# Attention value products evacuated in pairs through both halves of the `po` PSUM buffer

A Trainium2 kernel in raw Bass, reviewed for correctness before it was run.

## The reference

~~~python
import jax, jax.numpy as jnp
from jax import lax
import numpy as np
D_MODEL = 1024
BATCH = 1
SEQ = 256
DEPTH = 2
CHUNK = 64
HEAD_DIM = 64
N_Q_HEADS = D_MODEL // HEAD_DIM
GQA_GROUP = 8
N_KV_HEADS = N_Q_HEADS // GQA_GROUP
WINDOW = 128
WIN_CHUNKS = WINDOW // CHUNK
ROPE_THETA = 10000.0
CONV_CHANNELS = D_MODEL
CONV_WIDTH = 31
D_FF = 2816
FFN_CONV_WIDTH = 3
EPS = 1e-5
NEG_INF = -1e30
ATTN_W = N_Q_HEADS * HEAD_DIM
KV_W = N_KV_HEADS * HEAD_DIM
IN_PROJ = ATTN_W + 2 * KV_W + 2 * CONV_CHANNELS + 2 * D_MODEL
SPLITS = (ATTN_W, ATTN_W + KV_W, ATTN_W + 2 * KV_W, ATTN_W + 2 * KV_W + 2 * CONV_CHANNELS)
kernel_name = 'hybrid_swa_sink_conformer_conv_convffn'
def rmsnorm(x, g):
    xf = x.astype(jnp.float32)
    y = xf * lax.rsqrt(jnp.mean(xf * xf, axis=-1, keepdims=True) + EPS)
    return (y * g.astype(jnp.float32)).astype(x.dtype)
def layernorm(x, g, b):
    xf = x.astype(jnp.float32)
    mu = jnp.mean(xf, axis=-1, keepdims=True)
    xc = xf - mu
    y = xc * lax.rsqrt(jnp.mean(xc * xc, axis=-1, keepdims=True) + EPS)
    return (y * g.astype(jnp.float32) + b.astype(jnp.float32)).astype(x.dtype)
def rope_tables(positions):
    inv_freq = ROPE_THETA ** (-jnp.arange(0, HEAD_DIM, 2, dtype=jnp.float32) / HEAD_DIM)
    ang = positions.astype(jnp.float32)[..., None] * inv_freq
    return jnp.cos(ang), jnp.sin(ang)
def apply_rope(t, cos, sin):
    tf = t.astype(jnp.float32)
    t1, t2 = jnp.split(tf, 2, axis=-1)
    c = cos[:, :, None, :]
    s = sin[:, :, None, :]
    return jnp.concatenate([t1 * c - t2 * s, t2 * c + t1 * s], axis=-1).astype(t.dtype)
def causal_dwconv(x, w, b):
    k = w.shape[0]
    y = lax.conv_general_dilated(
        x, w[:, None, :].astype(x.dtype), window_strides=(1,), padding=[(k - 1, 0)],
        dimension_numbers=('NWC', 'WIO', 'NWC'), feature_group_count=x.shape[-1])
    return y + b
def _shift_chunks(t, o):
    if o == 0:
        return t
    pad = jnp.zeros_like(t[:, :o])
    return jnp.concatenate([pad, t[:, :-o]], axis=1)
def sliding_window_sink_attention(q, k, v, sinks):
    B, S = q.shape[0], q.shape[1]
    n_chunks = S // CHUNK
    offsets = list(range(WIN_CHUNKS - 1, -1, -1))
    qc = q.reshape(B, n_chunks, CHUNK, N_KV_HEADS, GQA_GROUP, HEAD_DIM)
    kc = k.reshape(B, n_chunks, CHUNK, N_KV_HEADS, HEAD_DIM)
    vc = v.reshape(B, n_chunks, CHUNK, N_KV_HEADS, HEAD_DIM)
    kb = jnp.concatenate([_shift_chunks(kc, o) for o in offsets], axis=2)
    vb = jnp.concatenate([_shift_chunks(vc, o) for o in offsets], axis=2)
    scale = HEAD_DIM ** -0.5
    s = jnp.einsum('bcqkgd,bcjkd->bckgqj', qc, kb).astype(jnp.float32) * scale
    key_chunk_off = jnp.repeat(jnp.array(offsets, dtype=jnp.int32), CHUNK)
    valid = (jnp.arange(n_chunks, dtype=jnp.int32)[:, None] - key_chunk_off[None, :]) >= 0
    s = jnp.where(valid[None, :, None, None, None, :], s, NEG_INF)
    sink = sinks.astype(jnp.float32).reshape(N_KV_HEADS, GQA_GROUP)[None, None, :, :, None, None]
    m = jnp.maximum(jnp.max(s, axis=-1, keepdims=True), sink)
    p = jnp.exp(s - m)
    denom = jnp.sum(p, axis=-1, keepdims=True) + jnp.exp(sink - m)
    probs = (p / denom).astype(v.dtype)
    o = jnp.einsum('bckgqj,bcjkd->bcqkgd', probs, vb)
    return o.reshape(B, S, ATTN_W)
def setup_inputs(seed: int = 0) -> dict:
    key = jax.random.key(seed)
    ks = jax.random.split(key, 20)
    f32 = jnp.float32
    def nrm(k, shape, scale):
        return jax.random.normal(k, shape, f32) * scale
    x = jax.random.normal(ks[0], (BATCH, SEQ, D_MODEL), f32)
    stream_offset = jax.random.randint(ks[1], (BATCH,), 0, 64, dtype=jnp.int32) * CHUNK
    positions = stream_offset[:, None] + jnp.arange(SEQ, dtype=jnp.int32)[None, :]
    return {
        'x': x,
        'positions': positions,
        'attn_norm_g': 1.0 + nrm(ks[2], (DEPTH, D_MODEL), 0.02),
        'w_in': nrm(ks[3], (DEPTH, D_MODEL, IN_PROJ), D_MODEL ** -0.5),
        'attn_sinks': nrm(ks[4], (DEPTH, N_Q_HEADS), 0.5),
        'w_attn_o': nrm(ks[5], (DEPTH, ATTN_W, D_MODEL), ATTN_W ** -0.5),
        'conv_dw_w': nrm(ks[6], (DEPTH, CONV_WIDTH, CONV_CHANNELS), CONV_WIDTH ** -0.5),
        'conv_dw_b': nrm(ks[7], (DEPTH, CONV_CHANNELS), 0.02),
        'conv_ln_g': 1.0 + nrm(ks[8], (DEPTH, CONV_CHANNELS), 0.02),
        'conv_ln_b': nrm(ks[9], (DEPTH, CONV_CHANNELS), 0.02),
        'w_conv_o': nrm(ks[10], (DEPTH, CONV_CHANNELS, D_MODEL), CONV_CHANNELS ** -0.5),
        'w_out': nrm(ks[11], (DEPTH, D_MODEL, D_MODEL), D_MODEL ** -0.5),
        'ffn_norm_g': 1.0 + nrm(ks[12], (DEPTH, D_MODEL), 0.02),
        'w_ffn_up': nrm(ks[13], (DEPTH, D_MODEL, 2 * D_FF), D_MODEL ** -0.5),
        'ffn_dw_w': nrm(ks[14], (DEPTH, FFN_CONV_WIDTH, 2 * D_FF), FFN_CONV_WIDTH ** -0.5),
        'ffn_dw_b': nrm(ks[15], (DEPTH, 2 * D_FF), 0.02),
        'w_ffn_down': nrm(ks[16], (DEPTH, D_FF, D_MODEL), D_FF ** -0.5),
        'final_norm_g': 1.0 + nrm(ks[17], (D_MODEL,), 0.02),
    }
def reference(x, positions, attn_norm_g, w_in, attn_sinks, w_attn_o, conv_dw_w, conv_dw_b,
              conv_ln_g, conv_ln_b, w_conv_o, w_out, ffn_norm_g, w_ffn_up, ffn_dw_w,
              ffn_dw_b, w_ffn_down, final_norm_g):
    B, S = x.shape[0], x.shape[1]
    cos, sin = rope_tables(positions)
    for l in range(DEPTH):
        h = rmsnorm(x, attn_norm_g[l])
        proj = h @ w_in[l]
        q, k, v, conv_in, gate_logits = jnp.split(proj, SPLITS, axis=-1)
        q = apply_rope(q.reshape(B, S, N_Q_HEADS, HEAD_DIM), cos, sin)
        k = apply_rope(k.reshape(B, S, N_KV_HEADS, HEAD_DIM), cos, sin)
        v = v.reshape(B, S, N_KV_HEADS, HEAD_DIM)
        y_attn = sliding_window_sink_attention(q, k, v, attn_sinks[l]) @ w_attn_o[l]
        ca, cb = jnp.split(conv_in, 2, axis=-1)
        u = ca * jax.nn.sigmoid(cb)
        u = causal_dwconv(u, conv_dw_w[l], conv_dw_b[l])
        u = jax.nn.silu(layernorm(u, conv_ln_g[l], conv_ln_b[l]))
        y_conv = u @ w_conv_o[l]
        g_attn, g_conv = jnp.split(gate_logits, 2, axis=-1)
        merged = jax.nn.sigmoid(g_attn) * y_attn + jax.nn.sigmoid(g_conv) * y_conv
        x = x + merged @ w_out[l]
        h = rmsnorm(x, ffn_norm_g[l])
        up = causal_dwconv(h @ w_ffn_up[l], ffn_dw_w[l], ffn_dw_b[l])
        gt, val = jnp.split(up, 2, axis=-1)
        x = x + (jax.nn.silu(gt) * val) @ w_ffn_down[l]
    return rmsnorm(x, final_norm_g)
_drawn_inputs = setup_inputs
def setup_inputs(seed=0):
    import zlib
    import numpy as np
    out = dict(_drawn_inputs(seed))
    spreads = {}
    factors = {'attn_norm_g': 4.548,
     'attn_sinks': 8.0,
     'conv_dw_b': 2.673,
     'conv_ln_g': 4.945,
     'conv_ln_b': 5.633,
     'ffn_norm_g': 2.891,
     'ffn_dw_b': 2.8,
     'final_norm_g': 2.871}
    for name, (base, spread) in spreads.items():
        noise = np.random.default_rng([zlib.crc32(name.encode()), seed]).standard_normal(out[name].shape)
        drawn = base * np.exp(spread * noise) if base else spread * noise
        out[name] = __import__('jax').numpy.asarray(drawn.astype(out[name].dtype))
    for name, factor in factors.items():
        out[name] = (out[name] * factor).astype(out[name].dtype)
    return out
~~~

## The kernel before

This version passed the check below.

Parts that the change does not touch are left out, as marked.

~~~python
import concourse.bass as bass
from concourse import mybir
from contextlib import ExitStack
DEPTH, D_MODEL, SEQ = 2, 1024, 256
CHUNK, HEAD_DIM, N_HEADS, N_KV = 64, 64, 16, 2
CONV_WIDTH, D_FF = 31, 2816
THETA, EPS = 10000.0, 1e-5
P = 128
NT = D_MODEL // P
T = SEQ
FT = D_FF // P
N_CHUNKS = SEQ // CHUNK
N_PAIRS = N_HEADS // 2
GROUPS = N_CHUNKS * N_KV
GROUP_PAIRS = N_PAIRS // N_KV
BLOCKS = 16
UNIT = BLOCKS * P
RING = 3
U_GLU, U_KV, U_Q, U_GATE = 0, 8, 9, 13
U_AO, U_CO, U_OUT, U_FFN = 21, 25, 29, 33
FFN_STEPS = FT // 2
UNITS = U_FFN + 3 * FFN_STEPS
PIECES = 4
PIECE = UNIT // PIECES
UNSCALED = RING
PIECE_LOADS = ((0, 1, 2, 2), (0, 0, 2, 2), (0, 0, 0, 0))
WARMUPS = 13
QUARTER = P // 4
USES = UNITS // RING
DOWN_BANKS, DOWN_PAIRS = (2, 0, 1, 2, 0, 1, 2, 1), (0, 0, 0, 1, 1, 2, 2, 3)
WIDE = 3
PA_G, PA_CB, PA_LG, PA_LB, PA_FG = 0, 8, 16, 24, 32
PA_CW = 40
PA_SINK = PA_CW + NT * CONV_WIDTH
PA_FW = PA_SINK + N_PAIRS
NPAR = PA_FW + 2 * FT * 4
C_FREQ, C_EPS, C_HALFPI, C_GAIN, C_ID = 0, 1, 2, 4, 20
NCONST, NEARLY = 148, 20
TAPS = CONV_WIDTH
CONV_PAIRS, POOL_TILE, LAST_TILE = ((0, 1), (3, 4), (5, 6)), 2, 7
FIRST_TAPS = (TAPS + 1) // 2
CONV_STEPS = TAPS * len(CONV_PAIRS) + FIRST_TAPS
CONV_BOUNDS = ((37, 42, 47, 51, 51), (39, 45, 51, 55, 59))
CONV_DONE = (2 * TAPS, 4 * TAPS, 6 * TAPS, 2 * CONV_STEPS)
PRODUCT_BUFFERS = 3
PRODUCT_UNITS = (7, 8, 9, 10, 11, 12, 14, 16, 17, 18, 19, 20, 21, 22)
PRODUCTS = (TAPS + 1) // 2
ADDITIONS = PRODUCTS - 1
assert len(PRODUCT_UNITS) == PRODUCTS - 2
ROUNDING = 1.5 * 2.0 ** 23
PI_BELOW = 3.1415925
ANGLE_SCALES = (2 ** 20, 2 ** 10, 1)
TABLE_STEPS = 3 + 5 * len(ANGLE_SCALES)
# ... lines 54 to 61 left out
def hybrid_encoder(nc, x_in, pos_in, const_in, par_in, gf_in, w_in, y_out):
    f32, f32r, i32 = mybir.dt.float32, mybir.dt.float32r, mybir.dt.int32
    ALU, ACT, AX = mybir.AluOpType, mybir.ActivationFunctionType, mybir.AxisListType
    ctx = ExitStack()
    with ctx:
        def sb(name, shape, dt=f32):
            return ctx.enter_context(nc.sbuf_tensor(name, shape, dt))
        def pb(name):
            return ctx.enter_context(nc.psum_tensor(name, [P, 2, T], f32))
        def sem(name):
            return ctx.enter_context(nc.semaphore(name))
# ... lines 73 to 98 left out
        kr = sb("kr", [P, N_KV, T])
        vwin = sb("vwin", [P, N_CHUNKS, P])
        probs = [sb(f"probs{i}", [P, GROUP_PAIRS, P]) for i in range(2)]
        probsT = [sb(f"probsT{i}", [P, GROUP_PAIRS, P]) for i in range(2)]
        top = sb("top", [P, GROUPS, GROUP_PAIRS, 2])
        less_top = sb("less_top", [P, GROUPS, GROUP_PAIRS, 2])
        mass = sb("mass", [P, GROUPS, GROUP_PAIRS, 2])
        whole, rstd = sb("whole", [P, GROUPS, GROUP_PAIRS]), sb("rstd", [P, T])
        rope_a = gate[:, 1, 4:6, :]
        f_both = [both[:, n, :, :] for both in (o_both, h_both) for n in range(NT)]
# ... lines 109 to 114 left out
        four = ctx.enter_context(nc.psum_tensor("four", [P, 4, 2, T], f32))
        pu = [four[:, s, :, :] for s in range(RING)]
        ps = [pb(f"ps{i}") for i in range(2)]
        pt, po, pc = pb("pt"), four[:, 3, :, :], pb("pc")
        banks = [four[:, 2:4, :, :], four[:, 0:2, :, :]]
        sums, lows = [pair[:, :, 0, :] for pair in banks], [pair[:, :, 1, :] for pair in banks]
        low_copies = [kr, kvraw]
        co_out = [sums[i % 2] if i < WIDE else four[:, 0, :, :] for i in range(4)]
        down = [ps[0], ps[1], pt, pc]
        four_rows = [four[:, n, :, :].rearrange("p a t -> p (a t)") for n in range(4)]
        down_rows = [four_rows[n] for n in (2, 0, 3, 1)]
        up, parts = [ps[0], ps[1]], [pt, pc]
        x_rows = gate[:, 0, :, :].rearrange("p n t -> p (n t)").rearrange("p (a c) -> p a c", a=2)
        gains = gate[:, 1, 0:4, :].rearrange("p (b n) t -> p b (n t)", b=2)
        square_rows = [tile[:, :, :].rearrange("p a t -> p (a t)") for tile in (kvraw, kr, vwin, probs[0])]
        row_sums, row_parts = sb("row_sums", [P, 4]), sb("row_parts", [P, 2])
        row_logs, row_roots = sb("row_logs", [P, 2]), sb("row_roots", [P, 2])
        angles = ps[0][:, 0, :]
        swish = [pt, pc]
        fold = [h32[:, n, :] for n in range(2)]
        outputs = po[:, 0, :].rearrange("p (b t) -> p b t", b=GROUP_PAIRS)
        raw_in = [sem(f"raw_in{s}") for s in range(RING)]
        piece_in = [[sem(f"piece_in{s}_{p}") for p in range(PIECES)] for s in range(RING)]
        hi_ready = [sem(f"hi_ready{s}") for s in range(RING)]
        lo_ready = [sem(f"lo_ready{s}") for s in range(RING)]
        unit_done = [sem(f"unit_done{s}") for s in range(RING)]
        x_in_s = [sem(f"x_in{p}") for p in range(NT // 2)]
        c_in, matrices_in, pos_s, gf_in_s = sem("const_in"), sem("matrices_in"), sem("pos_in"), sem("gf_in")
        par_in_s = [sem(f"par_in{l}") for l in range(DEPTH)]
        x_copied, folded = sem("x_copied"), sem("folded")
        squares_added = sem("squares_added")
        copied, x_kept, glu_scaled, abs_ready = sem("copied"), sem("x_kept"), sem("glu_scaled"), sem("abs_ready")
        first_added, half_low = sem("first_added"), sem("half_low")
        setup, table, act_table = sem("setup"), sem("table"), sem("act_table")
        par_ready, pad_zero = sem("par_ready"), sem("pad_zero")
        quarters_done, quarters_kept = sem("quarters_done"), sem("quarters_kept")
        up_low, up_sum = sem("up_low"), sem("up_sum")
        x_moved, rows_turned, rows_added = sem("x_moved"), sem("rows_turned"), sem("rows_added")
        row_sum, row_part, row_log, row_root = sem("row_sum"), sem("row_part"), sem("row_log"), sem("row_root")
# ... lines 154 to 160 left out
        s_done, mx_step, exp_done, den_step, p_ready = sem("s_done"), sem("mx_step"), sem("exp_done"), sem("den_step"), sem("p_ready")
        tr_done, pt_ready, pv_done, oh_ready, ol_ready = sem("tr_done"), sem("pt_ready"), sem("pv_done"), sem("oh_ready"), sem("ol_ready")
        xc_ready, t_ready, silu_ready, uh_ready, ul_ready = sem("xc_ready"), sem("t_ready"), sem("silu_ready"), sem("uh_ready"), sem("ul_ready")
        gate_ready, m_step = sem("gate_ready"), sem("m_step")
# ... lines 165 to 195 left out
        def _(sp):
            def load_unit(s, at):
                sp.dma_start(raw[s][:, :], w_in[at, :, :].rearrange("a p n -> p (a n)")).then_inc(raw_in[s], 16)
            def load_pieces(s, first, last):
                at = slice(first * PIECE, last * PIECE)
                sp.dma_start(raw[s][:, at], w_in[s:s + 1, :, at].rearrange("a p n -> p (a n)")).then_inc(piece_in[s][first], 16)
            def load_x(first, last):
                at = slice(2 * first, 2 * last)
                sp.dma_start(x[:, at, :], x_in[:, at, :]).then_inc(x_in_s[first], 16)
            load_x(0, 1)
            load_pieces(0, 0, 1)
# ... lines 207 to 228 left out
        def _(pool):
# ... lines 230 to 232 left out
            def split_low(s, n):
                pool.wait_ge(hi_ready[s], hi_count(n))
                nc.gpsimd.tensor_tensor(wlo[s][:, :], raw[s][:, :], whi[s][:, :].bitcast(f32), ALU.subtract).then_inc(lo_ready[s], 1)
            def split_low_in_halves():
                pool.wait_ge(hi_ready[0], hi_count(1))
                for at, ready in ((slice(0, UNIT // 2), half_low), (slice(UNIT // 2, UNIT), lo_ready[0])):
                    nc.gpsimd.tensor_tensor(wlo[0][:, at], raw[0][:, at], whi[0][:, at].bitcast(f32), ALU.subtract).then_inc(ready, 1)
            def add_products(l, n):
                pool.wait_ge(tap_products, l * PRODUCTS + n + 2)
# ... lines 242 to 251 left out
            for s in range(RING):
                for p in range(PIECES):
                    at = slice(p * PIECE, (p + 1) * PIECE)
                    pool.wait_ge(hi_ready[s], p + 1)
                    nc.gpsimd.tensor_tensor(wlo[s][:, at], raw[s][:, at], whi[s][:, at].bitcast(f32), ALU.subtract).then_inc(lo_ready[s], 1)
            for l in range(DEPTH):
                for r in range(1, U_FFN // RING):
# ... lines 259 to 274 left out
        def _(act):
            A = nc.scalar.activation
            act.dma_start(const[:, 0:NEARLY], const_in[:, 0:NEARLY]).then_inc(c_in, 16)
            def split_high(l, s, n):
                act.wait_ge(raw_in[s], (l * USES + n) * 16)
                act.wait_ge(unit_done[s], l * USES + n)
                A(whi[s][:, :], raw[s][:, :], ACT.Copy).then_inc(hi_ready[s], 1)
            def next_high(l, u):
                if u + RING < UNITS:
# ... lines 284 to 307 left out
            def high_piece(s, p):
                at = slice(p * PIECE, (p + 1) * PIECE)
                act.wait_ge(piece_in[s][PIECE_LOADS[s][p]], 16)
                A(whi[s][:, at], raw[s][:, at], ACT.Copy).then_inc(hi_ready[s], 1)
            def load_roots():
                act.preload_act_table_set("natural_log_exp_and_others")
# ... lines 314 to 318 left out
            def keep_quarters(bank, n):
                act.wait_ge(quarters_done, n)
                A(mean_parts, bank, ACT.Copy).then_inc(quarters_kept, 1)
            def gained_high(l, p, src):
                for t in (2 * p, 2 * p + 1):
# ... lines 324 to 326 left out
            def high_pair(high, ready, before, p, src):
                act.wait_ge(h32_ready, before + 2 * p + 2)
                A(high[:, 2 * p:2 * p + 2, :], src, ACT.Copy).then_inc(ready, 1)
            def square(p):
                A(po[:, :, :] if p == 0 else sq[:, 2 * p:2 * p + 2, :], x[:, 2 * p:2 * p + 2, :], ACT.Square).then_inc(sq_ready, 1)
            load_roots()
            act.wait_ge(c_in, 16)
# ... lines 334 to 356 left out
            for l in range(DEPTH):
                par = par_all[:, l * NPAR:(l + 1) * NPAR]
                for i in range(NT):
# ... lines 360 to 367 left out
                    if i == 1:
# ... lines 369 to 373 left out
                        taps = par[:, PA_CW:PA_CW + NT * CONV_WIDTH]
                        A(taps, taps, ACT.Copy, scale=0.5).then_inc(par_ready, 1)
                    if i > 1:
                        next_high(l, u)
                    if i == 3 and l == 0:
                        act.dma_start(par_all[:, NPAR:2 * NPAR], par_in[:, NPAR:2 * NPAR]).then_inc(par_in_s[1], 16)
                    if i == 2:
                        for pairs in (top, less_top):
                            for g in range(N_KV):
                                sinks = par[:, PA_SINK + GROUP_PAIRS * g:PA_SINK + GROUP_PAIRS * (g + 1)]
                                both = sinks.unsqueeze(1).to_broadcast([P, N_CHUNKS // 2, GROUP_PAIRS])
                                even, swapped = [pairs[:, N_CHUNKS * g + parity:N_CHUNKS * (g + 1):2, :, 1] for parity in range(2)]
                                A(even, both, ACT.Copy)
                                A(swapped[0:64], both[64:128], ACT.Copy)
                                A(swapped[64:128], both[0:64], ACT.Copy).then_inc(par_ready, 1)
                def swap_halves(n, src, tiles, scale):
                    if n:
                        act.wait_ge(rope_done, l * 10 + 2 * n)
                    for block in range(4):
                        rows, other = slice(32 * block, 32 * block + 32), slice(32 * (block ^ 1), 32 * (block ^ 1) + 32)
                        last = A(pt[rows, 0:tiles, :], src[other], ACT.Copy, scale=scale if block % 2 else -scale)
                    last.then_inc(rot_done, 1)
                if l == 0:
# ... lines 397 to 404 left out
                if l == 0:
                    next_high(l, u)
                swap_halves(0, pu[u % RING][:, 0:1, :], 1, HEAD_DIM ** -0.5)
                A(kvraw[:, 1, :], pu[u % RING][:, 1, :], ACT.Copy).then_inc(kv_raw, 1)
                if l > 0:
                    next_high(l, u)
                for i in range(4):
                    u = U_Q + i
                    act.wait_ge(unit_done[u % RING], finished(l, u))
                    if l == 0:
                        next_high(l, u)
                    swap_halves(1 + i, pu[u % RING][:, :, :], 2, 1.0)
                    if i == 1:
                        act.wait_ge(vt_done, l + 1)
                        A(vwin[0:CHUNK, 0, :], po[0:CHUNK, 0, 0:P], ACT.Copy).then_inc(v_ready, 1)
                        A(vwin[:, 1:N_CHUNKS, :], po[:, :, :].rearrange("p a (b t) -> p (a b) t", t=P)[:, 1:N_CHUNKS, :], ACT.Copy).then_inc(v_ready, 1)
                    if l > 0:
                        next_high(l, u)
                def evict_transposed(n):
                    act.wait_ge(tr_done, l * GROUPS + n + 1)
                    A(probsT[n % 2][:, :, :], pt[:, :, :].rearrange("p a (b t) -> p (a b) t", t=P), ACT.Copy).then_inc(pt_ready, 1)
                def high_of_o(n):
                    c, g = n % N_CHUNKS, n // N_CHUNKS
                    act.wait_ge(pv_done, l * GROUPS + n + 1)
                    A(oh[:, 4 * g:4 * g + 4, CHUNK * c:CHUNK * c + CHUNK], outputs, ACT.Copy).then_inc(oh_ready, 1)
                def exps(n):
                    keys = CHUNK if n % N_CHUNKS == 0 else P
                    g = n // N_CHUNKS
                    act.wait_ge(mx_step, (l * GROUPS + n) * 3 + 3)
                    scores = ps[n % 2][:, :, :].rearrange("p a (b t) -> p (a b) t", t=P)
                    A(mass[:, n, :, 0], mass[:, n, :, 0], ACT.Exp)
                    for j in range(GROUP_PAIRS):
                        last = A(probs[n % 2][:, j, 0:keys], scores[:, j, 0:keys], ACT.Exp,
                                 bias=less_top[:, n, j, 0:1], accum_out=mass[:, n, j, 1:2])
                    last.then_inc(exp_done, 1)
                def probabilities(n):
                    keys = CHUNK if n % N_CHUNKS == 0 else P
                    act.wait_ge(den_step, (l * GROUPS + n) * 2 + 2)
                    for j in range(GROUP_PAIRS):
                        pr = probs[n % 2][:, j, 0:keys]
                        last = A(pr, pr, ACT.Copy, scale=whole[:, n, j:j + 1])
                    last.then_inc(p_ready, 1)
                for i in range(NT):
                    u = U_GATE + i
                    if i >= 1:
                        evict_transposed(i - 1)
                    if l > 0 or i > 1:
                        exps(i)
                    elif i == 0:
                        exps(0)
                        exps(1)
                    if i >= 2:
                        high_of_o(i - 2)
                    probabilities(i)
                    if i == 4:
                        act.wait_ge(rope_done, l * 10 + 10)
                    act.wait_ge(unit_done[u % RING], finished(l, u))
                    A(gate[:, :, i, :], pu[u % RING][:, :, :], ACT.Tanh, scale=0.5).then_inc(gate_ready, 1)
                    next_high(l, u)
                evict_transposed(GROUPS - 1)
                high_of_o(GROUPS - 2)
                high_of_o(GROUPS - 1)
                keep_quarters(ps[0][:, 1, :], l * 1 + 1)
                next_high(l, U_AO)
                for p in range(NT // 2):
                    act.wait_ge(xc_ready, l * 4 + p + 1)
                    A(pc[:, :, :] if p == 0 else sq[:, 2 * p:2 * p + 2, :], cv[:, 2 * p:2 * p + 2, :], ACT.Square).then_inc(sq_ready, 1)
                next_high(l, U_AO + 1)
                load_roots()
                inverse_root(ps[1][:, 0, :], l * 4 + 3, l * 3 + 2, ps[1][:, 1, :])
# ... lines 475 to 485 left out
                def keep_low(i, u):
                    act.wait_ge(unit_done[u % RING], finished(l, u))
                    A(low_copies[i % 2][:, :, :], lows[i % 2], ACT.Copy).then_inc(up_low, 1)
                for i in range(4):
                    if i < WIDE:
                        keep_low(i, U_CO + i)
                    act.wait_ge(m_step, l * 12 + 4 + 2 * i + 2)
                    A(hh[:, 2 * i:2 * i + 2, :], co_out[i], ACT.Copy, scale=0.5).then_inc(hh_ready, 1)
                    next_high(l, U_CO + i)
                if l == DEPTH - 1:
                    act.dma_start(gate[:, 1, 0:4, :].rearrange("p n t -> p (n t)"), gf_in.partition_broadcast(P)).then_inc(gf_in_s, 16)
                for i in range(4):
# ... lines 498 to 500 left out
                    for t in (2 * i, 2 * i + 1):
                        last = A(uh[:, t, :], y[:, t % 2, :], ACT.Copy, scale=par[:, PA_FG + t:PA_FG + t + 1])
                    last.then_inc(uh_ready, 1)
                    next_high(l, U_OUT + i)
# ... lines 505 to 516 left out
                def hidden_high(i):
                    act.wait_ge(f_ready, k0 + i + 1)
                    A(f_both[i][:, 0, :], parts[i % 2][:, 1, :], ACT.Copy).then_inc(fh_ready, 1)
                for i in range(FT):
                    keep_low(i, U_FFN + i)
# ... lines 522 to 530 left out
                def next_input(p):
                    act.wait_ge(x_ready, l * 8 + 4 + p + 1)
                    A(po[:, :, :] if p == 0 else sq[:, 2 * p:2 * p + 2, :], down[p][:, :, :], ACT.Square).then_inc(sq_ready, 1)
                    gained_high(l + 1, p, down[p][:, :, :])
                def move_quarters(i):
# ... lines 536 to 573 left out
            act.wait_ge(y_gained, 1)
            A(y_rows[:, 3, :], down_rows[3], ACT.Copy, scale=row_roots[:, 1:2]).then_inc(y_last, 1)
            act.wait_ge(y_last, 1)
            act.dma_start(y_out[:, 3, :], y_rows[:, 3, :]).then_inc(y_out_s, 16)
        @block.vector
        def _(dve):
            V = nc.vector
            V.memset(vwin[CHUNK:P, 0, :], 0.0).then_inc(setup, 1)
            done = [0]
            def step(instruction):
# ... lines 584 to 599 left out
            def normalise(l):
                dve.wait_ge(rstd_ready, l * 3 + 1)
                def low(p):
                    dve.wait_ge(hh_ready, l * 8 + p + 1)
                    V.tensor_tensor(hl[:, 2 * p:2 * p + 2, :], down[p][:, :, :],
                                    hh[:, 2 * p:2 * p + 2, :].bitcast(f32), ALU.subtract).then_inc(hl_ready, 1)
                scale_glu(l, 0)
                scale_glu(l, 1)
# ... lines 608 to 628 left out
            def add_squares_of(l, p):
                dve.wait_ge(sq_ready, l * 12 + p + 1)
                if p > 1:
                    dve.wait_ge(first_added, l * 5 + 1)
                V.tensor_tensor(po[:, :, :], sq[:, 2 * p:2 * p + 2, :], po[:, :, :], ALU.add).then_inc(first_added, 1)
            def fold_first_squares(l):
                dve.wait_ge(sq_ready, l * 12 + 4)
                dve.wait_ge(first_added, l * 5 + 2)
                V.tensor_tensor(fold[0], sq[:, 7, :], po[:, 1, :], ALU.add).then_inc(first_added, 1)
                V.tensor_tensor(po[:, 0, :], sq[:, 6, :], po[:, 0, :], ALU.add).then_inc(first_added, 1)
                dve.wait_ge(first_added, l * 5 + 4)
                V.tensor_tensor(fold[1], fold[0], po[:, 0, :], ALU.add).then_inc(first_added, 1)
            dve.wait_ge(c_in, 16)
            for p in range(NT // 2):
# ... lines 643 to 655 left out
            for l in range(DEPTH):
# ... lines 657 to 702 left out
                def rotate(n, src, tiles, scale, outs):
# ... lines 704 to 711 left out
                    dve.wait_ge(rope_ab, l * 10 + 2 * n + 2)
                    for rows, out in outs:
                        last = V.tensor_tensor(out, a[rows], b[rows], ALU.add)
                    last.then_inc(rope_done, 2)
                def maxima(n):
                    keys = CHUNK if n % N_CHUNKS == 0 else P
                    scores = ps[n % 2][:, :, :].rearrange("p a (b t) -> p (a b) t", t=P)[:, :, 0:keys]
                    first = (l * GROUPS + n) * 3
# ... lines 720 to 726 left out
                dve.wait_ge(kv_raw, l + 1)
                rotate(0, pu[U_KV % RING][:, 0:1, :], 1, HEAD_DIM ** -0.5, [(slice(64 * g, 64 * g + 64), kr[64 * odd:64 * odd + 64, g:g + 1, :]) for g in range(N_KV) for odd in range(2)])
                conv(bounds[0], bounds[1])
                for i in range(4):
                    rotate(1 + i, pu[(U_Q + i) % RING][:, :, :], 2, 1.0, [(slice(0, P), qr[:, 2 * i:2 * i + 2, :])])
                    if i < 3:
                        conv(bounds[i + 1], bounds[i + 2])
                    if l == 0 and i == 2:
                        dve.wait_ge(par_ready, 5)
                        maxima(0)
                        maxima(1)
                def denominators(n):
                    keys = CHUNK if n % N_CHUNKS == 0 else P
                    first = (l * GROUPS + n) * 2
                    dve.wait_ge(exp_done, l * GROUPS + n + 1)
                    V.tensor_reduce(whole[:, n, :], mass[:, n, :, :], AX.X, ALU.add).then_inc(den_step, 1)
                    dve.wait_ge(den_step, first + 1)
                    if keys < P:
                        V.memset(probs[n % 2][:, :, keys:P], 0.0)
                    V.reciprocal(whole[:, n, :], whole[:, n, :]).then_inc(den_step, 1)
                def low_of_o(n):
                    c, g = n % N_CHUNKS, n // N_CHUNKS
                    dve.wait_ge(oh_ready, l * GROUPS + n + 1)
                    at = (slice(0, P), slice(4 * g, 4 * g + 4), slice(CHUNK * c, CHUNK * c + CHUNK))
                    V.tensor_tensor(ol[at], outputs, oh[at].bitcast(f32), ALU.subtract).then_inc(ol_ready, 1)
                dve.wait_ge(par_ready, l * 5 + 5)
                step_now = bounds[-1]
                if l == 0:
                    conv(step_now, step_now + 1)
                    denominators(0)
                    conv(step_now + 1, step_now + 6)
                    denominators(1)
                    conv(step_now + 6, step_now + 17)
                    step_now += 17
                for i in range(2 if l == 0 else 0, GROUPS):
                    taps = (4, 3) if i < CONV_STEPS - bounds[-1] - 6 * GROUPS else (3, 3)
                    if l == 0:
                        taps = (4, 3) if i < GROUPS - 1 else (3, 3)
                    maxima(i)
                    conv(step_now, step_now + taps[0])
                    denominators(i)
                    if i >= 2:
                        low_of_o(i - 2)
                    conv(step_now + taps[0], step_now + sum(taps))
                    step_now += sum(taps)
                low_of_o(GROUPS - 2)
                low_of_o(GROUPS - 1)
                def merge_attention(i):
                    u = U_AO + i
                    dve.wait_ge(gate_ready, l * NT + NT)
                    dve.wait_ge(unit_done[u % RING], finished(l, u))
                    g0 = gate[:, 0, 2 * i:2 * i + 2, :]
                    V.scalar_tensor_tensor(g0, g0, 1.0, pu[u % RING][:, :, :], ALU.add, ALU.mult).then_inc(m_step, 1)
                assert step_now == CONV_STEPS
                dve.wait_ge(stat_done, l * 4 + 2)
                for p in range(NT // 2):
                    c2 = cv[:, 2 * p:2 * p + 2, :]
                    V.tensor_tensor(c2, c2, ps[0][:, 0, :].unsqueeze(1).to_broadcast([P, 2, T]), ALU.subtract).then_inc(xc_ready, 1)
                for p in (1, 2):
                    dve.wait_ge(sq_ready, l * 12 + 4 + p + 1)
# ... lines 787 to 802 left out
                for p in range(NT // 2):
# ... lines 804 to 806 left out
                    V.tensor_tensor(ul[:, 2 * p:2 * p + 2, :], swish[p % 2][:, :, :], uh[:, 2 * p:2 * p + 2, :].bitcast(f32),
                                    ALU.subtract).then_inc(ul_ready, 1)
                    if p == 1:
                        merge_attention(2)
                merge_attention(3)
                dve.wait_ge(ul_ready, l * 12 + 8)
                for i in range(4):
# ... lines 814 to 825 left out
                    V.scalar_tensor_tensor(hl[:, 2 * i:2 * i + 2, :], y, 0.5, hh[:, 2 * i:2 * i + 2, :].bitcast(f32),
                                           ALU.mult, ALU.subtract).then_inc(hl_ready, 1)
                def input_low(i):
                    y = co_out[i]
# ... lines 830 to 889 left out
                def hidden_low(i):
                    dve.wait_ge(fh_ready, k0 + i + 1)
                    V.tensor_tensor(f_both[i][:, 1, :], parts[i % 2][:, 1, :], f_both[i][:, 0, :].bitcast(f32),
                                    ALU.subtract).then_inc(fl_ready, 1)
                for i in range(FT):
                    scale_up(i)
# ... lines 896 to 947 left out
        def _(pe):
            MM = nc.tensor.matmul
# ... lines 950 to 1013 left out
            for _ in range(WARMUPS):
                MM(pu[1][:, 0, 0:P], ones[:, :], ones[:, :], start=True, stop=True)
            ident = const[:, C_ID:C_ID + P]
            for l in range(DEPTH):
# ... lines 1018 to 1032 left out
                def scores(n):
                    g = n // N_CHUNKS
                    pe.wait_ge(rope_done, l * 10 + (6 if g == 0 else 10))
                    if n:
                        pe.wait_ge(exp_done, l * GROUPS + n)
                    for j in range(GROUP_PAIRS):
                        for m in (n, n + 1):
                            c = m % N_CHUNKS
                            keys, queries = slice(max(c - 1, 0) * CHUNK, (c + 1) * CHUNK), slice(CHUNK * c, CHUNK * c + CHUNK)
                            bank = ps[m % 2][:, :, :].rearrange("p a (b t) -> p (a b) t", t=P)
                            for odd in range(2):
                                rows, to = slice(64 * odd, 64 * odd + 64), slice(64 * (odd ^ (m % 2)), 64 * (odd ^ (m % 2)) + 64)
                                last = MM(bank[to, j, 0:keys.stop - keys.start], qr[rows, GROUP_PAIRS * g + j, queries],
                                          kr[rows, g, keys], start=True, stop=True)
                    last.then_inc(s_done, 2)
                def transpose_probs(n):
                    pe.wait_ge(p_ready, l * GROUPS + n + 1)
                    pe.wait_ge(rope_done, l * 10 + 10)
                    if n:
                        pe.wait_ge(pt_ready, l * GROUPS + n)
                    bank = pt[:, :, :].rearrange("p a (b t) -> p (a b) t", t=P)
                    for j in range(GROUP_PAIRS):
                        last = nc.tensor.transpose(bank[:, j, :], probs[n % 2][:, j, :], ident)
                    last.then_inc(tr_done, 1)
                def values(n):
                    c, g = n % N_CHUNKS, n // N_CHUNKS
                    pe.wait_ge(v_ready, l * 2 + 2)
                    pe.wait_ge(pt_ready, l * GROUPS + n + 1)
                    if n:
                        pe.wait_ge(ol_ready, l * GROUPS + n)
                    for odd in range(2):
                        rows, queries = slice(64 * odd, 64 * odd + 64), slice(CHUNK * (odd ^ (n % 2)), CHUNK * (odd ^ (n % 2)) + CHUNK)
                        last = MM(outputs[rows, :, :], vwin[:, c, HEAD_DIM * g:HEAD_DIM * g + HEAD_DIM],
                                  probsT[n % 2][:, :, queries], start=True, stop=True)
                    last.then_inc(pv_done, 1)
                def convolved(p):
                    return conv_step, l * 2 * CONV_STEPS + CONV_DONE[p]
                def squared(n):
                    return sq_ready, l * 12 + n
                h_ready = parts_ready(hh_ready, l * 8, hl_ready, l * 8)
                def unscaled_parts(p):
                    pe.wait_ge(uh_ready, l * 12 + p + 1)
                    pe.wait_ge(ul_ready, l * 12 + p + 1)
                def first_total():
                    pe.wait_ge(first_added, l * 5 + 5)
                    MM(po[:, 0, :], ones[:, :], fold[1], start=True, stop=True, skip_group_check=True).then_inc(stat_done, 1)
                if l == 0:
                    unit_by_parts(U_GLU, uh, ul, uh_ready, ul_ready)
                    unit_by_parts(U_GLU + 1, uh, ul, uh_ready, ul_ready, first_total)
                    pe.wait_ge(table, 7)
                    unit_by_parts(U_GLU + 2, uh, ul, uh_ready, ul_ready)
                else:
                    pe.wait_ge(x_ready, (l - 1) * 8 + 7)
# ... lines 1086 to 1107 left out
                pe.wait_ge(kv_raw, l + 1)
                windows = po[:, :, :].rearrange("p a (b t) -> p (a b) t", t=P)
                for c in range(1, N_CHUNKS):
                    nc.tensor.transpose(windows[:, c, :], kvraw[:, 1, CHUNK * (c - 1):CHUNK * (c + 1)], ident)
                nc.tensor.transpose(windows[0:CHUNK, 0, :], kvraw[:, 1, 0:CHUNK], ident).then_inc(vt_done, 1)
                for i in range(4):
                    if i < 3:
# ... lines 1115 to 1118 left out
                def group_half(i, group):
                    s, n = (U_AO + i) % RING, uses(l, U_AO + i)
                    if group == 0:
                        pe.wait_ge(*result_read(l, U_AO + i - RING))
                        pe.wait_ge(hi_ready[s], hi_count(n))
                        pe.wait_ge(lo_ready[s], lo_count(s, n))
                        pe.wait_ge(oh_ready, l * GROUPS + N_CHUNKS)
                        pe.wait_ge(ol_ready, l * GROUPS + N_CHUNKS)
                    else:
                        pe.wait_ge(oh_ready, l * GROUPS + GROUPS)
                        pe.wait_ge(ol_ready, l * GROUPS + GROUPS)
                    for m in range(2):
                        for k in range(GROUP_PAIRS * group, GROUP_PAIRS * (group + 1)):
                            last = product(pu[s][:, m, :], s, 2 * k + m, oh[:, k, :], ol[:, k, :],
                                           k == 0 and m == 0, k == NT - 1, True)
                    if group == 1:
                        last.then_inc(unit_done[s], 1)
                for i in range(GROUPS):
                    if i + 1 < GROUPS:
                        standard(U_GATE + i + 1, hh, hl, None, {(1, 0): lambda: scores(i + 1)} if i % 2 else {})
                    else:
                        group_half(0, 0)
                    if i == GROUPS - 1:
                        values(i - 1)
                    transpose_probs(i)
                    if 0 < i < GROUPS - 1:
                        values(i - 1)
                group_half(1, 0)
                values(GROUPS - 1)
                pe.wait_ge(exp_done, l * GROUPS + GROUPS - 1)
                pe.wait_ge(pool_conv, l + 1)
                sum_quarters(ps[0][:, 1, :], cv, range(0, 4), False, *convolved(1))
                sum_quarters(ps[0][:, 1, :], cv, range(4, 8), True, *convolved(3))
                group_half(0, 1)
                add_quarters(ps[0][:, 0, :], l * 1 + 1, True, True)
                group_half(1, 1)
                def sum_variance():
                    pe.wait_ge(squares_added, l * 5 + 5)
                    MM(ps[1][:, 0, :], ones[:, :], fold[1], start=True, stop=True, skip_group_check=True).then_inc(stat_done, 1)
                standard(U_AO + 2, oh, ol, None, {
                    (1, 2): sum_variance})
                standard(U_AO + 3, oh, ol)
                u_parts = parts_ready(uh_ready, l * 12 + 4, ul_ready, l * 12 + 4)
                merged = parts_ready(hh_ready, l * 8 + 4, hl_ready, l * 8 + 4)
                scaled = parts_ready(uh_ready, l * 12 + 8, ul_ready, l * 12 + 8)
                def high_products(u, to, both, ks, m):
                    for k in ks:
                        w = slice((2 * k + m) * P, (2 * k + m + 1) * P)
                        MM(to[:, m, :, :].rearrange("p a t -> p (a t)"), whi[u % RING][:, w], both[:, k, :, :].rearrange("p a t -> p (a t)"),
                           start=(k == 0), stop=False, skip_group_check=True)
                def low_products(u, to, both, ks, m):
                    for k in ks:
                        w = slice((2 * k + m) * P, (2 * k + m + 1) * P)
                        last = MM(to[:, m, 1, :], wlo[u % RING][:, w], both[:, k, 0, :], start=False, stop=(k == NT - 1), skip_group_check=True)
                    return last
                def wide_unit(u, to, both):
# ... lines 1175 to 1209 left out
                pe.wait_ge(folded, l * 5 + 5)
                MM(ps[0][:, 0, :], ones[:, :], fold[1], start=True, stop=True, skip_group_check=True).then_inc(stat_done, 1)
                pe.wait_ge(x_copied, l * 4 + 4)
                wide_unit(U_FFN + 1, banks[1], u_both)
# ... lines 1214 to 1280 left out
def kernel(**inputs):
# ... lines 1282 to 1339 left out
    args = [nc.dram_tensor("in_" + n, v.shape, mybir.dt.from_np(v.dtype), kind="ExternalInput").ap() for n, v in arrays.items()]
    out = nc.dram_tensor("out_y", (P, 2 * SEQ // P, D_MODEL // 2), mybir.dt.float32, kind="ExternalOutput").ap()
# ... lines 1342 to 1346 left out
~~~

## The change

The attention output used one half of `po`, so every `values(n)` had to wait until the previous group had been read by the scalar and vector engines. The change makes `outputs` a list of two halves and issues the value products of an even and an odd group back to back. The pair is announced with one `pv_done` increment of 2, and the high and low parts of both groups are then taken together on odd trips. The last two groups stay separate, so the tail of the attention is not delayed, and the tensor engine meets fewer waits between gate units.

~~~diff
--- before.py
+++ after.py
@@ -131,9 +131,9 @@
         row_logs, row_roots = sb("row_logs", [P, 2]), sb("row_roots", [P, 2])
         angles = ps[0][:, 0, :]
         swish = [pt, pc]
         fold = [h32[:, n, :] for n in range(2)]
-        outputs = po[:, 0, :].rearrange("p (b t) -> p b t", b=GROUP_PAIRS)
+        outputs = [po[:, a, :].rearrange("p (b t) -> p b t", b=GROUP_PAIRS) for a in range(2)]
         raw_in = [sem(f"raw_in{s}") for s in range(RING)]
         piece_in = [[sem(f"piece_in{s}_{p}") for p in range(PIECES)] for s in range(RING)]
         hi_ready = [sem(f"hi_ready{s}") for s in range(RING)]
         lo_ready = [sem(f"lo_ready{s}") for s in range(RING)]
@@ -425,9 +425,9 @@
                     A(probsT[n % 2][:, :, :], pt[:, :, :].rearrange("p a (b t) -> p (a b) t", t=P), ACT.Copy).then_inc(pt_ready, 1)
                 def high_of_o(n):
                     c, g = n % N_CHUNKS, n // N_CHUNKS
                     act.wait_ge(pv_done, l * GROUPS + n + 1)
-                    A(oh[:, 4 * g:4 * g + 4, CHUNK * c:CHUNK * c + CHUNK], outputs, ACT.Copy).then_inc(oh_ready, 1)
+                    A(oh[:, 4 * g:4 * g + 4, CHUNK * c:CHUNK * c + CHUNK], outputs[n % 2], ACT.Copy).then_inc(oh_ready, 1)
                 def exps(n):
                     keys = CHUNK if n % N_CHUNKS == 0 else P
                     g = n // N_CHUNKS
                     act.wait_ge(mx_step, (l * GROUPS + n) * 3 + 3)
@@ -452,9 +452,10 @@
                         exps(i)
                     elif i == 0:
                         exps(0)
                         exps(1)
-                    if i >= 2:
+                    if i % 2 and i >= 3:
+                        high_of_o(i - 3)
                         high_of_o(i - 2)
                     probabilities(i)
                     if i == 4:
                         act.wait_ge(rope_done, l * 10 + 10)
@@ -747,9 +748,9 @@
                 def low_of_o(n):
                     c, g = n % N_CHUNKS, n // N_CHUNKS
                     dve.wait_ge(oh_ready, l * GROUPS + n + 1)
                     at = (slice(0, P), slice(4 * g, 4 * g + 4), slice(CHUNK * c, CHUNK * c + CHUNK))
-                    V.tensor_tensor(ol[at], outputs, oh[at].bitcast(f32), ALU.subtract).then_inc(ol_ready, 1)
+                    V.tensor_tensor(ol[at], outputs[n % 2], oh[at].bitcast(f32), ALU.subtract).then_inc(ol_ready, 1)
                 dve.wait_ge(par_ready, l * 5 + 5)
                 step_now = bounds[-1]
                 if l == 0:
                     conv(step_now, step_now + 1)
@@ -764,9 +765,10 @@
                         taps = (4, 3) if i < GROUPS - 1 else (3, 3)
                     maxima(i)
                     conv(step_now, step_now + taps[0])
                     denominators(i)
-                    if i >= 2:
+                    if i % 2 and i >= 3:
+                        low_of_o(i - 3)
                         low_of_o(i - 2)
                     conv(step_now + taps[0], step_now + sum(taps))
                     step_now += sum(taps)
                 low_of_o(GROUPS - 2)
@@ -1057,15 +1059,18 @@
                 def values(n):
                     c, g = n % N_CHUNKS, n // N_CHUNKS
                     pe.wait_ge(v_ready, l * 2 + 2)
                     pe.wait_ge(pt_ready, l * GROUPS + n + 1)
-                    if n:
+                    if n and (n % 2 == 0 or n == GROUPS - 1):
                         pe.wait_ge(ol_ready, l * GROUPS + n)
                     for odd in range(2):
                         rows, queries = slice(64 * odd, 64 * odd + 64), slice(CHUNK * (odd ^ (n % 2)), CHUNK * (odd ^ (n % 2)) + CHUNK)
-                        last = MM(outputs[rows, :, :], vwin[:, c, HEAD_DIM * g:HEAD_DIM * g + HEAD_DIM],
+                        last = MM(outputs[n % 2][rows, :, :], vwin[:, c, HEAD_DIM * g:HEAD_DIM * g + HEAD_DIM],
                                   probsT[n % 2][:, :, queries], start=True, stop=True)
-                    last.then_inc(pv_done, 1)
+                    if n >= GROUPS - 2:
+                        last.then_inc(pv_done, 1)
+                    elif n % 2:
+                        last.then_inc(pv_done, 2)
                 def convolved(p):
                     return conv_step, l * 2 * CONV_STEPS + CONV_DONE[p]
                 def squared(n):
                     return sq_ready, l * 12 + n
@@ -1139,11 +1144,12 @@
                     else:
                         group_half(0, 0)
                     if i == GROUPS - 1:
                         values(i - 1)
+                    elif i and i % 2 == 0:
+                        values(i - 2)
+                        values(i - 1)
                     transpose_probs(i)
-                    if 0 < i < GROUPS - 1:
-                        values(i - 1)
                 group_half(1, 0)
                 values(GROUPS - 1)
                 pe.wait_ge(exp_done, l * GROUPS + GROUPS - 1)
                 pe.wait_ge(pool_conv, l + 1)
~~~

## The check

The check is the build for the chip, then a run in the instruction-level simulator with its race detector on. The run must end, and the outputs must be finite and agree with the reference within bounds. The ways it can end:

A. it passes
B. a data race: two accesses to the same memory (SBUF, PSUM or DRAM) that nothing orders, a PSUM bank conflict among them
C. a semaphore race: a wait that different increments can meet, or an increment or clear that is not ordered with a wait and can change what the wait sees
D. deadlock or hang: instructions wait on each other for ever, whether the build finds the cycle, the simulator stops, or the run times out
E. NaN or inf turns up in an output or on the way
F. wrong values: finite, but they differ from the reference by more than the check allows
G. a read of memory that was never written or still holds another tile's data, or an access out of bounds
H. the build refuses the kernel: no space, an operand or instruction that the hardware rules do not allow, or a check of the builder such as low-precision accumulation
I. the chip stops the program with an error

## The review, before the run

**PSUM bank of `po` (most risk).** `po = four[:, 3, :, :]` is [128, 2, 256] fp32. Per partition that is 2 × 256 × 4 = 2048 bytes, exactly one bank. `outputs[0]` and `outputs[1]` are therefore different columns of the same bank, in all four quadrants.

- PE against readers, pairs: `values(0)` gives no increment and `values(1)` gives 2, so `high_of_o(0)` cannot start before both products are complete. `values(2)` waits for `ol_ready` ≥ 2, which implies both highs and both lows are done. `values(4)` and `values(6)` wait for 4 and 6 in the same way. Safe.
- PE against readers, tail: `values(7)` writes half 1 and waits for `ol_ready` ≥ 7, so the reads of group 6 are over. Safe.
- ACT against DVE: on trip 3 ACT runs `high_of_o(0)` and then `high_of_o(1)`, with no wait on DVE between them. `low_of_o(0)` waits only for `oh_ready` ≥ l*8+1, which the first copy meets. From then on DVE reads `outputs[0]` while ACT reads `outputs[1]`, and nothing orders the two.
- The same holds for high(3) with low(2), and for high(5) with low(4), in both layers.

In the old code this could not happen. `values(n+1)` waited for `low_of_o(n)`, and `high_of_o(n+1)` waited for `values(n+1)`.

The overlap is also real in time. ACT goes from `exps(3)` straight to two 256-column copies, roughly 400 ns each. DVE needs only a small reduce and a reciprocal before it stands at `low_of_o(0)`, so that subtraction runs beside the second copy.

The Trainium skill's page "PSUM — Partial Sum Buffer" says that ScalarE and VectorE on one bank and quadrant collide even when both read and their columns are disjoint. The visible older code looks careful about this. `dve.wait_ge(kv_raw, l + 1)` precedes `rotate(0, ...)`, which does not use `kvraw`. Its likely purpose is to keep DVE off `pu[U_KV % RING]` until ACT has copied the other half of that bank.

The remaining doubt is whether the detector treats two reads of one bank as a conflict.

**Semaphore counts.** `pv_done` per layer is 2+2+2+1+1 = 8 = GROUPS. The waits l*8+n+1 are met at 2, 2, 4, 4, 6, 6, 7, 8. `oh_ready` and `ol_ready` still get 8 per layer, in group order on ACT and DVE (0,1 at trip 3; 2,3 at 5; 4,5 at 7; 6,7 after). Increments of 2 already occur on `s_done`.

**Deadlock.**
- PE trip 2 needs evict(0) and evict(1), and ACT reaches both before trip 2's `probabilities`.
- PE trip 4 needs low(1) from DVE trip 3, which needs `values(1)`.
- PE trip 7's `values(6)` needs low(5) and so high(5) and exps(7). Its scores were issued on PE trip 5.
- `values(7)` needs low(6), from high(6), after `values(6)` gives 7. No cycle.

**`probsT` reuse.** evict(2) overwrites `probsT[0]` after `tr_done` 3. `transpose_probs(2)` now follows `values(0)` and `values(1)` on PE. evict(3) is covered likewise by `transpose_probs(3)`. Safe.

**`probs` and `pt`.** exps(i) still follows evict(i-1), and transposes still wait on `pt_ready`. Unchanged.

**Half 1 of `po`.** Earlier it held the V windows, and `values` waits for `v_ready` l*2+2, after ACT read both halves. Later PE writes to `po` follow `group_half(0, 1)`, which waits for `ol_ready` l*8+8. Safe.

**Written bits.** Each product has `start=True, stop=True` and nothing is accumulating in `po`. A later start clears bits, not data, so half 0 keeps its values.

**Shapes and numerics.** Each half views as [128, 4, 64], as before. Head and parity selection are untouched.

Least trust: the pair `high_of_o(i - 2)` on ACT beside `low_of_o(i - 3)` on DVE.

A 33%, B 60%, C 2%, D 2%, E 0%, F 1%, G 1%, H 1%, I 0%.
Forecast: B.

## The result

The version failed with a data race.

~~~text
PsumBankConflict: PSUM bank conflict (core 0): DVE READ(four) and the earlier Activation READ(four) both use PSUM bank 3, partitions 0-31, and nothing orders them: the earlier instruction is Activation instruction #157 and engine DVE is only synchronized with Activation instructions through #156. Two engines may not access one 2048-byte PSUM bank within the same 32-partition quadrant at the same time, reads included and whether or not their bytes overlap (here partitions 0-127 on Activation and 0-127 on DVE): the bank is one single-ported RAM per partition and the hardware does not arbitrate. On trn2 the NEFF runs to completion and NRT reports TRAINIUM_NC_ERROR_TYPE_PSUM_COLLISION (NRT_EXEC_COMPLETED_WITH_ERR, code 1004), a colliding read can return corrupted data and a colliding Activation or DVE write is mostly dropped; measured for every pairing of a PE write, an Activation read or write and a DVE read or write in one block, clean across quadrants and across banks. Order the two with a semaphore wait, or put them on different banks. (neuron-cc's scheduler fences such pairs, in a pass concourse does not run; Tile serializes the accesses to each PSUM bank.)
Prior Instruction I-974 : ACT Activation wait:S[pv_done]>=2 out=[dt.float32r@o_both_set+64:[[4096, 128], [512, 4], [1, 64]]] in=[dt.float32@four_set+1792:[[2048, 128], [1, 256]], 0, 1, 0] func=ActivationFunctionType.Copy  update:S[oh_ready]++1
Current Instruction I-2776 : DVE TensorTensor wait:S[oh_ready]>=1 out=[dt.float32r@o_both_set+256:[[4096, 128], [512, 4], [1, 64]]] in=[dt.float32@four_set+1536:[[2048, 128], [1, 256]], dt.float32@o_both_set:[[4096, 128], [512, 4], [1, 64]]] op=AluOpType.subtract  update:S[ol_ready]++1
~~~

## The repair

A later version passed the same check. Against the failing version:

~~~diff
--- before.py
+++ after.py
@@ -127,18 +127,19 @@
         x_rows = gate[:, 0, :, :].rearrange("p n t -> p (n t)").rearrange("p (a c) -> p a c", a=2)
         gains = gate[:, 1, 0:4, :].rearrange("p (b n) t -> p b (n t)", b=2)
         square_rows = [tile[:, :, :].rearrange("p a t -> p (a t)") for tile in (kvraw, kr, vwin, probs[0])]
         row_sums, row_parts = sb("row_sums", [P, 4]), sb("row_parts", [P, 2])
         row_logs, row_roots = sb("row_logs", [P, 2]), sb("row_roots", [P, 2])
         angles = ps[0][:, 0, :]
         swish = [pt, pc]
         fold = [h32[:, n, :] for n in range(2)]
         outputs = [po[:, a, :].rearrange("p (b t) -> p b t", b=GROUP_PAIRS) for a in range(2)]
+        output_pair = po[:, :, :].rearrange("p a (b t) -> p a b t", b=GROUP_PAIRS)
         raw_in = [sem(f"raw_in{s}") for s in range(RING)]
         piece_in = [[sem(f"piece_in{s}_{p}") for p in range(PIECES)] for s in range(RING)]
         hi_ready = [sem(f"hi_ready{s}") for s in range(RING)]
         lo_ready = [sem(f"lo_ready{s}") for s in range(RING)]
         unit_done = [sem(f"unit_done{s}") for s in range(RING)]
         x_in_s = [sem(f"x_in{p}") for p in range(NT // 2)]
         c_in, matrices_in, pos_s, gf_in_s = sem("const_in"), sem("matrices_in"), sem("pos_in"), sem("gf_in")
         par_in_s = [sem(f"par_in{l}") for l in range(DEPTH)]
         x_copied, folded = sem("x_copied"), sem("folded")
@@ -421,18 +422,23 @@
                     if l > 0:
                         next_high(l, u)
                 def evict_transposed(n):
                     act.wait_ge(tr_done, l * GROUPS + n + 1)
                     A(probsT[n % 2][:, :, :], pt[:, :, :].rearrange("p a (b t) -> p (a b) t", t=P), ACT.Copy).then_inc(pt_ready, 1)
                 def high_of_o(n):
                     c, g = n % N_CHUNKS, n // N_CHUNKS
                     act.wait_ge(pv_done, l * GROUPS + n + 1)
                     A(oh[:, 4 * g:4 * g + 4, CHUNK * c:CHUNK * c + CHUNK], outputs[n % 2], ACT.Copy).then_inc(oh_ready, 1)
+                def high_of_both(n):
+                    c, g = n % N_CHUNKS, n // N_CHUNKS
+                    act.wait_ge(pv_done, l * GROUPS + n + 2)
+                    both = oh[:, 4 * g:4 * g + 4, CHUNK * c:CHUNK * c + 2 * CHUNK].rearrange("p b (a t) -> p a b t", a=2)
+                    A(both, output_pair, ACT.Copy).then_inc(oh_ready, 2)
                 def exps(n):
                     keys = CHUNK if n % N_CHUNKS == 0 else P
                     g = n // N_CHUNKS
                     act.wait_ge(mx_step, (l * GROUPS + n) * 3 + 3)
                     scores = ps[n % 2][:, :, :].rearrange("p a (b t) -> p (a b) t", t=P)
                     A(mass[:, n, :, 0], mass[:, n, :, 0], ACT.Exp)
                     for j in range(GROUP_PAIRS):
                         last = A(probs[n % 2][:, j, 0:keys], scores[:, j, 0:keys], ACT.Exp,
                                  bias=less_top[:, n, j, 0:1], accum_out=mass[:, n, j, 1:2])
@@ -448,20 +454,19 @@
                     u = U_GATE + i
                     if i >= 1:
                         evict_transposed(i - 1)
                     if l > 0 or i > 1:
                         exps(i)
                     elif i == 0:
                         exps(0)
                         exps(1)
                     if i % 2 and i >= 3:
-                        high_of_o(i - 3)
-                        high_of_o(i - 2)
+                        high_of_both(i - 3)
                     probabilities(i)
                     if i == 4:
                         act.wait_ge(rope_done, l * 10 + 10)
                     act.wait_ge(unit_done[u % RING], finished(l, u))
                     A(gate[:, :, i, :], pu[u % RING][:, :, :], ACT.Tanh, scale=0.5).then_inc(gate_ready, 1)
                     next_high(l, u)
                 evict_transposed(GROUPS - 1)
                 high_of_o(GROUPS - 2)
                 high_of_o(GROUPS - 1)
@@ -744,37 +749,42 @@
                     dve.wait_ge(den_step, first + 1)
                     if keys < P:
                         V.memset(probs[n % 2][:, :, keys:P], 0.0)
                     V.reciprocal(whole[:, n, :], whole[:, n, :]).then_inc(den_step, 1)
                 def low_of_o(n):
                     c, g = n % N_CHUNKS, n // N_CHUNKS
                     dve.wait_ge(oh_ready, l * GROUPS + n + 1)
                     at = (slice(0, P), slice(4 * g, 4 * g + 4), slice(CHUNK * c, CHUNK * c + CHUNK))
                     V.tensor_tensor(ol[at], outputs[n % 2], oh[at].bitcast(f32), ALU.subtract).then_inc(ol_ready, 1)
+                def low_of_both(n):
+                    c, g = n % N_CHUNKS, n // N_CHUNKS
+                    dve.wait_ge(oh_ready, l * GROUPS + n + 2)
+                    at = (slice(0, P), slice(4 * g, 4 * g + 4), slice(CHUNK * c, CHUNK * c + 2 * CHUNK))
+                    high, low = [half[at].rearrange("p b (a t) -> p a b t", a=2) for half in (oh, ol)]
+                    V.tensor_tensor(low, output_pair, high.bitcast(f32), ALU.subtract).then_inc(ol_ready, 2)
                 dve.wait_ge(par_ready, l * 5 + 5)
                 step_now = bounds[-1]
                 if l == 0:
                     conv(step_now, step_now + 1)
                     denominators(0)
                     conv(step_now + 1, step_now + 6)
                     denominators(1)
                     conv(step_now + 6, step_now + 17)
                     step_now += 17
                 for i in range(2 if l == 0 else 0, GROUPS):
                     taps = (4, 3) if i < CONV_STEPS - bounds[-1] - 6 * GROUPS else (3, 3)
                     if l == 0:
                         taps = (4, 3) if i < GROUPS - 1 else (3, 3)
                     maxima(i)
                     conv(step_now, step_now + taps[0])
                     denominators(i)
                     if i % 2 and i >= 3:
-                        low_of_o(i - 3)
-                        low_of_o(i - 2)
+                        low_of_both(i - 3)
                     conv(step_now + taps[0], step_now + sum(taps))
                     step_now += sum(taps)
                 low_of_o(GROUPS - 2)
                 low_of_o(GROUPS - 1)
                 def merge_attention(i):
                     u = U_AO + i
                     dve.wait_ge(gate_ready, l * NT + NT)
                     dve.wait_ge(unit_done[u % RING], finished(l, u))
                     g0 = gate[:, 0, 2 * i:2 * i + 2, :]
~~~

## Which parts matter

Each of these was run through the same check:

- only the part of the repair at lines 136 to 136 (from `raw_in = [sem(f"raw_in{s}") for s in range(RING)]`) of the failing version: failed with a data race, as before
- the repair without its part at lines 457 to 458 (from `high_of_o(i - 3)`) of the failing version: passed the check
- the repair without its part at lines 770 to 771 (from `low_of_o(i - 3)`) of the failing version: passed the check

## Why

**The fault.** `po = four[:, 3, :, :]` is [128, 2, 256] fp32. That is 2048 bytes per partition, exactly one PSUM bank. The change splits it into `outputs[0]` and `outputs[1]`, which hold different columns of the same bank.

On odd trips from 3 on ACT then runs
`high_of_o(i - 3)`
`high_of_o(i - 2)`
one after the other. DVE runs
`low_of_o(i - 3)`
`low_of_o(i - 2)`.
The first low part waits only for its own high part, through `dve.wait_ge(oh_ready, l * GROUPS + n + 1)`. The second high part waits only for `pv_done`, which the paired increment of 2 has already met. Nothing orders the second ACT read against the first DVE read.

**From code to message.**
- The prior instruction waits for `S[pv_done]>=2`. From `l * GROUPS + n + 1 = 2` follow l = 0 and n = 1. Its input starts at element 1792 = 3 × 512 + 256, which is half 1 of `po`, and its output offset 64 is chunk 1. It is `high_of_o(1)`, called on trip i = 3.
- The current instruction waits for `S[oh_ready]>=1`, so l = 0 and n = 0. Its input starts at 1536 = 3 × 512, which is half 0. It is `low_of_o(0)`, also on trip i = 3.
- `oh_ready` reaches 1 with `high_of_o(0)`, the ACT copy just before. This agrees with DVE being synchronized "through #156" while the conflicting read is #157.

In the earlier version a chain ordered these reads. `values(n + 1)` waited for `ol_ready`, and `high_of_o(n + 1)` waited for the `pv_done` of `values(n + 1)`. The change drops the `ol_ready` wait in `values(1)`, `values(3)` and `values(5)`. The pairs 2/3 and 4/5, and layer 1, have the same gap by the code; the message names only the first.

**What removes it.** Either of two parts is enough.
- `low_of_both(i - 3)` waits with `dve.wait_ge(oh_ready, l * GROUPS + n + 2)`. Both high copies are then complete before DVE reads. The repair without its ACT call change still passed.
- `high_of_both(i - 3)` reads both halves in one instruction and adds 2 to `oh_ready`. The counter jumps from n to n + 2, so even the old `low_of_o(i - 3)` cannot start before all ACT reads of the pair are done. The repair without its DVE call change also passed.

Each is a real ordering, so the repair cures the fault. In the other direction, the next pair's high copies wait for `pv_done`. PE gives that only after `values(2)`, `values(4)` or `values(6)` has waited for `ol_ready` at 2, 4 or 6. In the tail, `values(7)` waits for 7 before `high_of_o(7)` can run.

**What does not matter.** Defining `output_pair` alone left the race, as its run shows. A helper that is defined but not called changes nothing. The repair leaves the `values` waits, the paired `pv_done` increments and the new PE order alone, so they needed no correction.

**Not settled.** No run shows whether a bare extra wait for `oh_ready` on DVE before `low_of_o(i - 3)`, at `l * GROUPS + i - 1`, would do; by the counts it should (not run). No timing of any version is shown.

## On a chip

Yes, it can do harm: the skill's PSUM page reports that ScalarE and VectorE reads overlapping in one bank and quadrant raise `PSUM_COLLISION` (status 1004) and mostly return wrong data, even at disjoint columns. The tool message names the same status and says that a colliding read can return corrupted data. Whether these two reads would overlap in time on a given run is not shown; the code only leaves them free to do so.

## The review in hindsight

The forecast was right, and it named the exact pair that the tool reports, `high_of_o(1)` beside `low_of_o(0)`. Two steps decided it: the size count that puts both halves of `po` in one bank, and the reading of the waits on trip 3, set against the old chain through `values(n+1)`.

The 33% left on a pass came from one stated doubt, "whether the detector treats two reads of one bank as a conflict". The PSUM page it had already used counts read against read on disjoint columns as a collision, so the rule itself was not in doubt, only the tool's coverage.

One supporting step is loose. "DVE needs only a small reduce and a reciprocal before it stands at `low_of_o(0)`" leaves out `conv(step_now, step_now + taps[0])`, which stands before `denominators(i)` on the same trip. The claimed overlap in time was therefore not established. The race did not need it, because the missing order is enough.

## What to carry to other kernels

When one PSUM buffer is split into halves so that work can run in pairs, work out whether both halves lie in one 2 KiB bank; if they do, disjoint columns do not keep two engines from colliding in a quadrant that both touch. List every pair of engines that touch that bank, reads against reads included, and find the wait that orders each pair. When a change removes a wait, ask which other engines it had been ordering through a chain. In this kernel, making the second reader wait for the whole pair, or reading the pair in one instruction with one increment of 2, restored the order within a pair; the order towards the next pair came from the `ol_ready` waits in `values`, and has to be checked separately.
